# Causal masking of the short prompt-attention rows moved from TensorE into the VectorE row-maximum step

A Trainium2 kernel in raw Bass, reviewed for correctness before it was run.

## The reference

~~~python
import math
import jax, jax.numpy as jnp
from jax import lax
import numpy as np
D_MODEL = 1024
BATCH = 1
SEQ = 1024
DEPTH = 1
DEC_BATCH = 8
DEC_SEQ = 8
PAST_LEN = 2048
PAGE_SIZE = 128
N_HEADS = 8
NOPE_DIM = 64
ROPE_DIM = 32
V_HEAD = 64
Q_LORA = 384
KV_LORA = 256
ATTN_WIDTH = N_HEADS * V_HEAD
CONV_CH = 512
CONV_K = 31
IN_WIDTH = Q_LORA + KV_LORA + ROPE_DIM + 2 * CONV_CH
MIX_WIDTH = ATTN_WIDTH + CONV_CH
D_FF = ((8 * D_MODEL // 3 + 255) // 256) * 256
PLE_DIM = 256
ROPE_THETA = 10000.0
Q_BLOCK = 128
EPS = 1e-6
NEG_INF = -1e30
SCALE = 1.0 / math.sqrt(NOPE_DIM + ROPE_DIM)
kernel_name = "hymba_conformer_mla_decoder_step"
F32 = jnp.float32
def rms_norm(x, g):
    xf = x.astype(F32)
    y = xf * lax.rsqrt(jnp.mean(xf * xf, axis=-1, keepdims=True) + EPS)
    return (y * g.astype(F32)).astype(x.dtype)
def layer_norm(x, g, b):
    xf = x.astype(F32)
    mu = jnp.mean(xf, axis=-1, keepdims=True)
    var = jnp.mean(jnp.square(xf - mu), axis=-1, keepdims=True)
    y = (xf - mu) * lax.rsqrt(var + EPS) * g.astype(F32) + b.astype(F32)
    return y.astype(x.dtype)
def rope_tables(pos):
    inv = 1.0 / (ROPE_THETA ** (jnp.arange(0, ROPE_DIM, 2, dtype=F32) / ROPE_DIM))
    ang = pos.astype(F32)[:, None] * inv[None, :]
    return jnp.cos(ang), jnp.sin(ang)
def apply_rope(x, cos, sin):
    x1, x2 = jnp.split(x.astype(F32), 2, axis=-1)
    return jnp.concatenate([x1 * cos - x2 * sin, x2 * cos + x1 * sin], axis=-1).astype(x.dtype)
def mixer_inputs(h, pos, lp):
    z = h @ lp["w_in"]
    c_q, c_kv, k_pe, u = jnp.split(z, [Q_LORA, Q_LORA + KV_LORA, Q_LORA + KV_LORA + ROPE_DIM], axis=-1)
    c_q = rms_norm(c_q, lp["q_lora_norm"])
    q = (c_q @ lp["w_uq"]).reshape(*c_q.shape[:-1], N_HEADS, NOPE_DIM + ROPE_DIM)
    cos, sin = rope_tables(pos)
    q_nope = rms_norm(q[..., :NOPE_DIM], lp["q_nope_norm"])
    q_pe = apply_rope(rms_norm(q[..., NOPE_DIM:], lp["q_pe_norm"]), cos[:, None], sin[:, None])
    c_kv = rms_norm(c_kv, lp["kv_norm"])
    k_pe = apply_rope(rms_norm(k_pe, lp["k_pe_norm"]), cos, sin)
    return q_nope, q_pe, c_kv, k_pe, u
def expand_kv(c_kv, lp):
    k_nope = (c_kv @ lp["w_uk"]).reshape(*c_kv.shape[:-1], N_HEADS, NOPE_DIM)
    k_nope = rms_norm(k_nope, lp["k_nope_norm"])
    v = (c_kv @ lp["w_uv"]).reshape(*c_kv.shape[:-1], N_HEADS, V_HEAD)
    return k_nope, v
def attn_scores(q_nope, q_pe, k_nope, k_pe):
    s = jnp.einsum("bqhd,bkhd->bhqk", q_nope, k_nope).astype(F32)
    s = s + jnp.einsum("bqhr,bkr->bhqk", q_pe, k_pe).astype(F32)
    return s * SCALE
def attend_prompt(q_nope, q_pe, c_kv, k_pe, lp):
    B, T = q_nope.shape[:2]
    k_nope, v = expand_kv(c_kv, lp)
    kpos = jnp.arange(T)
    def block(i):
        s0 = i * Q_BLOCK
        qn = lax.dynamic_slice_in_dim(q_nope, s0, Q_BLOCK, axis=1)
        qp = lax.dynamic_slice_in_dim(q_pe, s0, Q_BLOCK, axis=1)
        sc = attn_scores(qn, qp, k_nope, k_pe)
        qpos = s0 + jnp.arange(Q_BLOCK)
        sc = jnp.where(kpos[None, :] <= qpos[:, None], sc, NEG_INF)
        p = jax.nn.softmax(sc, axis=-1)
        return jnp.einsum("bhqk,bkhd->bqhd", p.astype(v.dtype), v)
    o = lax.map(block, jnp.arange(T // Q_BLOCK))
    return jnp.moveaxis(o, 0, 1).reshape(B, T, ATTN_WIDTH)
def online_update(carry, sc, v):
    m, l, acc = carry
    m_new = jnp.maximum(m, jnp.max(sc, axis=-1))
    alpha = jnp.exp(m - m_new)
    p = jnp.exp(sc - m_new[..., None])
    l = l * alpha + jnp.sum(p, axis=-1)
    acc = acc * alpha[..., None] + jnp.einsum("bhqk,bkhd->bhqd", p, v.astype(F32))
    return (m_new, l, acc)
def attend_sample(q_nope, q_pe, c_kv, k_pe, cache_ckv, cache_kpe, page_table, layer, lp):
    Bd, Tq = q_nope.shape[:2]
    init = (jnp.full((Bd, N_HEADS, Tq), NEG_INF, F32),
            jnp.zeros((Bd, N_HEADS, Tq), F32),
            jnp.zeros((Bd, N_HEADS, Tq, V_HEAD), F32))
    def page_step(carry, pages):
        ckv = cache_ckv[layer, pages]
        kpe = cache_kpe[layer, pages]
        k_nope, v = expand_kv(ckv.astype(q_nope.dtype), lp)
        sc = attn_scores(q_nope, q_pe, k_nope, kpe.astype(q_pe.dtype))
        return online_update(carry, sc, v), None
    carry, _ = lax.scan(page_step, init, page_table.T)
    k_nope, v = expand_kv(c_kv, lp)
    sc = attn_scores(q_nope, q_pe, k_nope, k_pe)
    idx = jnp.arange(Tq)
    sc = jnp.where(idx[None, :] <= idx[:, None], sc, NEG_INF)
    m, l, acc = online_update(carry, sc, v)
    o = (acc / l[..., None]).astype(q_nope.dtype)
    return jnp.transpose(o, (0, 2, 1, 3)).reshape(Bd, Tq, ATTN_WIDTH)
def conv_mixer(u, conv_state, lp):
    a, g = jnp.split(u, 2, axis=-1)
    glu = a * jax.nn.sigmoid(g)
    xc = jnp.concatenate([conv_state.astype(glu.dtype), glu], axis=1)
    y = lax.conv_general_dilated(xc, lp["conv_w"][:, None, :].astype(glu.dtype), (1,), "VALID",
                                 dimension_numbers=("NWC", "WIO", "NWC"),
                                 feature_group_count=CONV_CH) + lp["conv_b"]
    y = jax.nn.silu(layer_norm(y, lp["conv_ln_g"], lp["conv_ln_b"]))
    return y, xc[:, -(CONV_K - 1):]
def layer_forward(x, pe, pos, conv_state, attend, lp):
    h = rms_norm(x, lp["norm_mix"])
    q_nope, q_pe, c_kv, k_pe, u = mixer_inputs(h, pos, lp)
    attn = attend(q_nope, q_pe, c_kv, k_pe)
    conv, new_conv = conv_mixer(u, conv_state, lp)
    mix = jnp.concatenate([rms_norm(attn, lp["norm_out_attn"]), rms_norm(conv, lp["norm_out_conv"])], axis=-1)
    x = x + mix @ lp["w_out"]
    h = rms_norm(x, lp["norm_ffn"])
    x = x + (jax.nn.silu(h @ lp["w_gate"]) * (h @ lp["w_up"])) @ lp["w_down"]
    x = x + jax.nn.sigmoid(rms_norm(x, lp["norm_ple"]) @ lp["w_ple_gate"]) * (pe @ lp["w_ple_proj"])
    return x, c_kv, k_pe, new_conv
def setup_inputs(seed: int = 0) -> dict:
    key = jax.random.key(seed)
    ks = iter(jax.random.split(key, 48))
    def nrm(shape, scale=1.0):
        return jax.random.normal(next(ks), shape, F32) * scale
    def gain(n):
        return 1.0 + nrm((DEPTH, n), 0.05)
    n_pages = PAST_LEN // PAGE_SIZE
    n_used = DEC_BATCH * n_pages
    n_pool = n_used + n_used // 4
    page_table = jax.random.permutation(next(ks), n_pool)[:n_used].reshape(DEC_BATCH, n_pages).astype(jnp.int32)
    return {
        "x_prompt": nrm((BATCH, SEQ, D_MODEL)),
        "x_sample": nrm((DEC_BATCH, DEC_SEQ, D_MODEL)),
        "cache_ckv": nrm((DEPTH, n_pool, PAGE_SIZE, KV_LORA)),
        "cache_kpe": nrm((DEPTH, n_pool, PAGE_SIZE, ROPE_DIM)),
        "state_conv": nrm((DEPTH, DEC_BATCH, CONV_K - 1, CONV_CH), 0.5),
        "page_table": page_table,
        "p_prompt": nrm((DEPTH, BATCH, SEQ, PLE_DIM)),
        "p_sample": nrm((DEPTH, DEC_BATCH, DEC_SEQ, PLE_DIM)),
        "norm_mix": gain(D_MODEL),
        "w_in": nrm((DEPTH, D_MODEL, IN_WIDTH), D_MODEL ** -0.5),
        "q_lora_norm": gain(Q_LORA),
        "w_uq": nrm((DEPTH, Q_LORA, N_HEADS * (NOPE_DIM + ROPE_DIM)), Q_LORA ** -0.5),
        "kv_norm": gain(KV_LORA),
        "w_uk": nrm((DEPTH, KV_LORA, N_HEADS * NOPE_DIM), KV_LORA ** -0.5),
        "w_uv": nrm((DEPTH, KV_LORA, N_HEADS * V_HEAD), KV_LORA ** -0.5),
        "q_nope_norm": gain(NOPE_DIM),
        "k_nope_norm": gain(NOPE_DIM),
        "q_pe_norm": gain(ROPE_DIM),
        "k_pe_norm": gain(ROPE_DIM),
        "conv_w": nrm((DEPTH, CONV_K, CONV_CH), CONV_K ** -0.5),
        "conv_b": nrm((DEPTH, CONV_CH), 0.02),
        "conv_ln_g": gain(CONV_CH),
        "conv_ln_b": nrm((DEPTH, CONV_CH), 0.02),
        "norm_out_attn": gain(ATTN_WIDTH),
        "norm_out_conv": gain(CONV_CH),
        "w_out": nrm((DEPTH, MIX_WIDTH, D_MODEL), MIX_WIDTH ** -0.5),
        "norm_ffn": gain(D_MODEL),
        "w_gate": nrm((DEPTH, D_MODEL, D_FF), D_MODEL ** -0.5),
        "w_up": nrm((DEPTH, D_MODEL, D_FF), D_MODEL ** -0.5),
        "w_down": nrm((DEPTH, D_FF, D_MODEL), D_FF ** -0.5),
        "norm_ple": gain(D_MODEL),
        "w_ple_gate": nrm((DEPTH, D_MODEL, D_MODEL), D_MODEL ** -0.5),
        "w_ple_proj": nrm((DEPTH, PLE_DIM, D_MODEL), PLE_DIM ** -0.5),
    }
def reference(x_prompt, x_sample, cache_ckv, cache_kpe, state_conv, page_table, p_prompt, p_sample,
              norm_mix, w_in, q_lora_norm, w_uq, kv_norm, w_uk, w_uv, q_nope_norm, k_nope_norm,
              q_pe_norm, k_pe_norm, conv_w, conv_b, conv_ln_g, conv_ln_b, norm_out_attn, norm_out_conv,
              w_out, norm_ffn, w_gate, w_up, w_down, norm_ple, w_ple_gate, w_ple_proj):
    B, T = x_prompt.shape[:2]
    Bd, Tq = x_sample.shape[:2]
    pos_prompt = jnp.arange(T)
    pos_sample = PAST_LEN + jnp.arange(Tq)
    zero_conv = jnp.zeros((B, CONV_K - 1, CONV_CH), x_prompt.dtype)
    xp, xs = x_prompt, x_sample
    ckv_p, kpe_p, conv_p, ckv_s, kpe_s, conv_s = [], [], [], [], [], []
    for i in range(DEPTH):
        lp = {
            "norm_mix": norm_mix[i], "w_in": w_in[i], "q_lora_norm": q_lora_norm[i], "w_uq": w_uq[i],
            "kv_norm": kv_norm[i], "w_uk": w_uk[i], "w_uv": w_uv[i], "q_nope_norm": q_nope_norm[i],
            "k_nope_norm": k_nope_norm[i], "q_pe_norm": q_pe_norm[i], "k_pe_norm": k_pe_norm[i],
            "conv_w": conv_w[i], "conv_b": conv_b[i], "conv_ln_g": conv_ln_g[i], "conv_ln_b": conv_ln_b[i],
            "norm_out_attn": norm_out_attn[i], "norm_out_conv": norm_out_conv[i], "w_out": w_out[i],
            "norm_ffn": norm_ffn[i], "w_gate": w_gate[i], "w_up": w_up[i], "w_down": w_down[i],
            "norm_ple": norm_ple[i], "w_ple_gate": w_ple_gate[i], "w_ple_proj": w_ple_proj[i],
        }
        att_p = lambda qn, qp, ckv, kpe, lp=lp: attend_prompt(qn, qp, ckv, kpe, lp)
        att_s = lambda qn, qp, ckv, kpe, lp=lp, i=i: attend_sample(qn, qp, ckv, kpe, cache_ckv, cache_kpe,
                                                                   page_table, i, lp)
        xp, c1, k1, v1 = layer_forward(xp, p_prompt[i], pos_prompt, zero_conv, att_p, lp)
        xs, c2, k2, v2 = layer_forward(xs, p_sample[i], pos_sample, state_conv[i], att_s, lp)
        ckv_p.append(c1); kpe_p.append(k1); conv_p.append(v1)
        ckv_s.append(c2); kpe_s.append(k2); conv_s.append(v2)
    return (xp, xs, jnp.stack(ckv_p), jnp.stack(kpe_p), jnp.stack(conv_p),
            jnp.stack(ckv_s), jnp.stack(kpe_s), jnp.stack(conv_s))
_drawn_inputs = setup_inputs
def setup_inputs(seed=0):
    import zlib
    import numpy as np
    out = dict(_drawn_inputs(seed))
    spreads = {}
    factors = {'q_pe_norm': 6.385,
     'conv_ln_b': 5.203,
     'norm_ple': 8.0,
     'q_nope_norm': 4.556,
     'k_nope_norm': 3.422}
    for name, (base, spread) in spreads.items():
        noise = np.random.default_rng([zlib.crc32(name.encode()), seed]).standard_normal(out[name].shape)
        drawn = base * np.exp(spread * noise) if base else spread * noise
        out[name] = __import__('jax').numpy.asarray(drawn.astype(out[name].dtype))
    for name, factor in factors.items():
        out[name] = (out[name] * factor).astype(out[name].dtype)
    return out
~~~

## The kernel before

This version passed the check below.

Parts that the change does not touch are left out, as marked.

~~~python
from contextlib import ExitStack, contextmanager
import numpy as np
import concourse.bass as bass
from concourse import mybir
P = 128
DM = 1024
SEQ = 1024
NSEQ, TQ = 8, 8
NS = NSEQ * TQ
PAST, PAGE = 2048, 128
NPAGE = PAST // PAGE
NH, DN, DR, DV = 8, 64, 32, 64
DQ = DN + DR
QL, KL = 384, 256
CC, CK = 512, 31
HIST = CK - 1
INW = QL + KL + DR + 2 * CC
DFF = 2816
PLE = 256
EPS = 1e-6
SCALE = 1.0 / float(np.sqrt(np.float32(DN + DR)))
NEG = -1e30
TILES = SEQ // P
NT = TILES + 1
NTOK = SEQ + NS
KC = DM // P
LC = KL // P
CCH = CC // P
HALF = 512
GROUPS = DFF // (2 * P)
KT = DFF // P // 2
DN_PRODUCTS = ["P1", "P6", "P7", "P5", "P4", "P3", "P2"]
DN_SAMPLE = {"P1": 0, "P2": 0, "P3": 1}
DN_STEPS = [step for p in DN_PRODUCTS for k in range(KT) for step in
            [(p, k)] + ([("B12", k)] if p == "P3" and k in (0, 2, 4, 6, 8) else []) + ([("B12", k + 1)] if p == "P3" and k == KT - 2 else [])]
DN_LEFT = {"P1": 0, "P2": 1, "P4": 2, "P5": 3, "P6": 4, "P7": 5, "P3": 6}
DN_RIGHT = {"P5": 0, "P7": 1, "P4": 2, "P6": 3}
DN_PLAIN = {"P1": (0, 0), "B12": (0, 1), "P2": (1, 0), "P3": (1, 1)}
DN_BANKS = {p: ((6, 7, 2, 5), (3, 4, 1, 0))[i % 2] for i, p in enumerate(DN_PRODUCTS)}
DN_S_BANK = {"P1": 0, "P3": 6, "P2": 3}
DN_ADDS = {"P1": [(0, 0), (0, 1), (1, 0), (1, 1)], "P6": [(0, 1), (1, 0), (1, 1)], "P7": [(1, 0), (1, 1)], "P5": [(0, 1), (1, 1)],
           "P4": [(1, 0)], "P3": [(0, 1)], "P2": [(0, 0)]}
DN_TILES = [(p, t) for p in DN_PRODUCTS for t in (["s"] if p in DN_SAMPLE else []) + list(range(4))]
DN_EVAC = {tile: i + 1 for i, tile in enumerate(DN_TILES)}
DN_DONE = {tile: i + 1 for i, tile in enumerate(tile for tile in DN_TILES if tile[1] != 3)}
DN_RING, DN_LEAD = 6, 3
STEPS = TILES * NH // 2
SPLITS = [(0, -1), (0, 1), (1, -1), (1, 1), (0, 0), (1, 0)]
SPLIT_FOR = {(1, 0): 2, (0, 0): 5, (1, 1): 4, (0, 1): 6}
PART_PAGES = (0, 4, 8)
STAT_PAGES = ((0, 4), (4, 8), (8, 12), (12, 14), (14, 16))
NSTAT = len(STAT_PAGES)
FIRST_TAP_PAGES = (0, 1, 2, 4, 5, 6, 8, 9, 10, 12, 13, 14)
TAP_PAGES = (4, 6, 8, 9, 9, 9, 10, 13, 14)
PART_LOADS = (4 * 16, (4 + NPAGE) * 16, 8 * 16)
HT = 64
NHT = NTOK // HT
PAIRS = DFF // P
TH = NTOK // 2
TC = TH // 2
KH = KC // 2
GATE_LOADS = 64
SUM_PARTS = {"a": (0, 224), "b": (224, 352), "c": (352, 480), "d": (480, TH)}
PARTS = {"A": (0, TC), "B": (TC, TH)}
PRODUCTS = ["P1", "P2", "P6", "P5", "P7", "P3", "P4"]
NP = len(PRODUCTS)
LEFT = {"P1": "A11", "P6": "S2", "P2": "A12", "P5": "S1", "P7": "S3", "P3": "S4", "P4": "A22"}
RIGHT = {"P1": "B11", "P6": "T2", "P2": "B21", "P5": "T1", "P7": "T3", "P3": "B22", "P4": "T4"}
PRODUCT_BANK = {"P1": 0, "P2": 2, "P6": 4, "P5": 6, "P7": 0, "P3": 2, "P4": 4}
FIRST_PRODUCTS = [(0, "P1"), (0, "P2"), (1, "P1"), (1, "P2"), (0, "P3"), (0, "P6"), (0, "P5"), (0, "P7"), (0, "P4"),
                  (1, "P6"), (1, "P5"), (1, "P7"), (1, "P3"), (1, "P4")]
FIRST_LEFT = [(0, "A11"), (0, "A12"), (0, "S2"), (1, "A11"), (1, "A12"), (0, "S4"), (0, "S1"), (0, "S3"), (0, "A22"),
              (1, "S2"), (1, "S1"), (1, "S3"), (1, "S4"), (1, "A22")]
FIRST_RESULTS = [(0, "C11"), (1, "C11"), (0, "U2"), (0, "V5"), (0, "C22"), (0, "U3"), (0, "C12"), (0, "C21"),
                 (1, "U2"), (1, "V5"), (1, "C22"), (1, "U3"), (1, "C12"), (1, "C21")]
RESULTS = ["C11", "U2", "V5", "C22", "U3", "C12", "C21"]
FIRST_SUMS = [(0, "S3"), (0, "S1"), (0, "S2"), (0, "S4"), (1, "S3"), (1, "S1"), (1, "S2"), (1, "S4")]
HIGH_B = ["B11A", "B11B", "B21A", "B21B", "B22A", "T2A", "B22B", "T2B", "T1A", "T1B", "T3A", "T3B", "T4A", "T4B"]
B_DVE = ["low B11A", "low B11B", "low B21A", "T1a", "T2a", "low B21B", "T1b", "T3a", "T2b", "T3b", "T4a",
         "T1c", "T2c", "T3c", "low B22A", "T1d", "T2d", "T3d", "low B22B", "T4b", "low T2A", "T4c", "T4d", "low T2B",
         "low T1A", "low T1B", "low T3A", "low T3B", "low T4A", "low T4B"]
LATW = QL + KL + DR
LAT = QL // P + LC
ZCOLS = ((0, QL), (QL, KL + DR))
GBLOCKS = [(0, 256), (256, 384), (640, 448)]
GTILES = [2, 5, NT]
UNITS = [(0, 0), (1, 0), (0, 1), (1, 1), (0, 2), (1, 2), (2, 0), (2, 1), (2, 2), (3, 0), (3, 1), (3, 2)]
NU = len(UNITS)
YQ = NSEQ // 4
QC = NH // 2 * TQ
CW = NH // 2 * DN + 2 * QC
WO_ORDER = [0, 1, 6, 7, 2, 3, 4, 5]
W_ORDER = ["gw0g", "gw0a", "gw1", "wl0", "wl1", "wl2", "wl3", "gw2", "gw3", "wq", "wk", "wv", "cw"] + [f"cq{b}" for b in range(NSEQ)] + [f"wo{k}" for k in WO_ORDER]
CHUNK_AFTER = [1, 4, 6]
SEQ_TILES = [TILES] + list(range(TILES))
OUT_TILES = [7, 6, 0, 1, 2, 3, 4, 5, TILES]
PLE_TILES = [2, 3, 4, 5, 0, 1, 6, TILES, 7]
WO_PAGE = dict(zip(WO_ORDER, (3, 4, 8, 10, 11, 13, 14)))
# ... lines 99 to 101 left out
ALU = mybir.AluOpType
ACT = mybir.ActivationFunctionType
AXX = mybir.AxisListType.X
COLS = {}
# ... lines 106 to 108 left out
NCOL = sum(k for _, k in COLS.values())
# ... lines 110 to 124 left out
def build(nc, A, O):
    ctx = ExitStack()
    with ctx:
        ctx.enter_context(nc.allow_non_contiguous_dma("weights by slices, gains broadcast"))
        def sb(name, shape, dt=F32):
            return ctx.enter_context(nc.sbuf_tensor(name, shape, dt))
        def sem(name):
            return ctx.enter_context(nc.semaphore(name))
# ... lines 133 to 137 left out
        def late(name, at, n, dt):
            with ExitStack() as places:
                if at:
                    places.enter_context(nc.sbuf_tensor(name + "_before", [P, at], F32))
                w = places.enter_context(nc.sbuf_tensor(name, [P, n], dt))
# ... lines 143 to 157 left out
        with nc.sbuf_tensor("prob_s", [P, 2, 512], F32) as prob_s:
# ... lines 159 to 172 left out
        with nc.sbuf_tensor("wo_hi7", [P, DM], F32R) as wo_hi7:
            pass
        w_uk = sb("w_uk", [P, LC, NH * DN])
        with nc.sbuf_tensor("wo_hi6", [P, DM], F32R) as wo_hi6:
# ... lines 177 to 179 left out
        with nc.sbuf_tensor("arena", [P, arena_cols], F32) as arena:
            pass
        def window(name, at, shape, dt):
            n = int(np.prod(shape))
            with ExitStack() as places:
                if at:
                    places.enter_context(nc.sbuf_tensor(name + "_before", [P, at], F32))
                w = places.enter_context(nc.sbuf_tensor(name, [P, n], dt))
# ... lines 188 to 217 left out
        R = Region(0)
# ... lines 219 to 222 left out
        R = Region(0)
# ... lines 224 to 226 left out
        R = Region(lo_at)
# ... lines 228 to 230 left out
        R = Region(scr_at)
# ... lines 232 to 238 left out
        R = Region(scr_at)
        tap_rows = R.take(CC)[0:CK, :]
        gain_rows = R.take(P)[0:NCOL, :]
        R = Region(y0_at)
# ... lines 243 to 247 left out
        R = Region(shared_end)
# ... lines 249 to 267 left out
        R = Region(ring_at)
# ... lines 269 to 274 left out
        R = Region(shared_end)
        mix_tok = R.take(NT, 2 * CC)
        attn_tok, conv_tok = mix_tok[:, :, 0:CC], mix_tok[:, :, CC:2 * CC]
        V = conv_tok
# ... lines 279 to 284 left out
        R = Region(b_keep_end - 2 * CC)
# ... lines 286 to 289 left out
        R = Region(b_keep_end)
# ... lines 291 to 294 left out
        R = Region(0)
# ... lines 296 to 301 left out
        R = Region(b_keep_end)
# ... lines 303 to 330 left out
        R = Region(lo_at + TILES * NH * P)
        ident_r = Region(y0_at - 2 * P).take_split("ident_r", P)[1]
        causal_r = Region(y0_at - P).take_split("causal_r", P)[1]
        prob = [R.take(SEQ), glu_s[:, :, :, :].rearrange("p a b c -> p (a b c)")[:, 0:SEQ]]
        spare = [TILES * NH * P, R.at, s_self_end + 2 * SEQ, kpe_end]
        assert TILES * NH * P + 512 <= lo_at and R.at + 512 <= y0_at - 2 * P and 2 * PT0 <= 2 * SEQ + 4 * 512 and PT0 <= 2 * SEQ and s_self_end + 2 * SEQ + 512 <= cw_end and kpe_end + 512 <= arena_cols
        R = Region(s_self_end)
        k_hi = [[R.take_split(f"k_hi1{hp}", SEQ) for hp in range(2)]]
        q_hi = [[[Region(spare[2 * hp + a]).take_split(f"q_hi1{hp}{a}", 512) for a in range(2)] for hp in range(2)]]
        R = Region(cw_end)
        k_hi.append([R.take_split(f"k_hi0{hp}", SEQ) for hp in range(2)])
        q_hi.append([[R.take_split(f"q_hi0{hp}{a}", 512) for a in range(2)] for hp in range(2)])
        oT = attn_tok[:, TILES, :]
        R = Region(0)
        x2 = R.take(NT, DM)
        assert R.at <= s_low_end
        R = Region(NT * DM)
        _, wo_hi01 = R.take_split("wo_hi01", 2, DM)
        assert R.at == s_low_end
        w_out = R.take_window("w_out", KC, DM)
        _, wo_lo_r = Region(s_low_end).take_split("wo_lo", KC, DM)
        w_out_end = R.at
        R = Region(w_out_end)
        raw_at = R.at
        w_raw = [R.take_window("w_raw0", 2, KC, P), R.take_window("w_raw1", 2, KC, P)]
        _, wo_hi23 = Region(w_out_end + 2 * DM).take_split("wo_hi23", 2, DM)
# ... lines 357 to 365 left out
        F = {}
# ... lines 367 to 369 left out
        R = Region(h_end)
# ... lines 371 to 374 left out
        R = Region(cw_end)
# ... lines 376 to 380 left out
        R = Region(kpe_end - NPAGE * DR)
        conv_n = R.take(CC)
        ln_b = R.take(CC)
        R = Region(cw_end - CC)
# ... lines 385 to 422 left out
        act_mid = nc.dram_tensor("act_mid", (KT, 7, P, HALF), F32).ap()
        act_s_mid = nc.dram_tensor("act_s_mid", (KT, 2, P, NS), F32).ap()
        wt_mid = nc.dram_tensor("wt_mid", (KT, 4, P, HALF), F32).ap()
        x_mid = nc.dram_tensor("x_mid", (P, 4, DM), F32).ap()
        SLOT = [OUT_TILES.index(t) for t in range(NT)]
        R = Region(s_low_end)
# ... lines 429 to 437 left out
        R = Region(b_keep_end + 3 * N2)
        sg = R.take(DM)
        R = Region(h_end)
        y_out = [R.take(DM), R.take(DM)]
        R = Region(act_at)
# ... lines 443 to 446 left out
        ps = ctx.enter_context(nc.psum_tensor("ps", [P, 8, 512], F32))
        S = {}
# ... lines 449 to 456 left out
        HD2 = DR // 2
        def unit_of(g, k):
            s = k % TILES
            return k // TILES, s, 7 - s // 2 if g else s // 2, s % 2
# ... lines 461 to 468 left out
        def long_count(k):
            return k + 1 + (k + 1) // 2
        def s_view(g, k):
            return ps[:, 2 * (k % 2):2 * (k % 2) + 2, :].rearrange("p a n -> p (a n)") if g else ps[:, 4, :]
        def prob_of(g, k):
            return prob[k % 2] if g else prob_s[:, k % 2, :]
        def nmax_of(g, k):
            _, _, i, hp = unit_of(g, k)
            return st(120 + 2 * i + hp)
        def sum_at(c, g, i=0, hp=0):
            return 136 + 16 * (c % 2) + 8 * g + 2 * (i % 4) + hp
        def pT_blocks(at, step, count):
# ... lines 481 to 502 left out
        KPE_AT = CW - QC
# ... lines 504 to 509 left out
        def nt_act(act, stage, n, src, rows, col, scratch):
            nc.scalar.activation(scratch[0:rows, :], src, ACT.Square,
                                 accum_out=st(col)[0:rows]).then_inc(s_(stage + "_sumsq"), 1)
        def nt_dve_mean(dve, stage, n, rows, col):
            dve.wait_ge(s_(stage + "_sumsq"), n)
            nc.vector.tensor_scalar(st(col + 1)[0:rows], st(col)[0:rows], 1.0 / DM, EPS, ALU.mult,
                                    ALU.add).then_inc(s_(stage + "_ms"), 1)
        def nt_dve_scale(dve, stage, n, src, rows, col, out):
            dve.wait_ge(s_(stage + "_rstd"), n)
# ... lines 519 to 538 left out
        OUT = (2, 6)
# ... lines 540 to 576 left out
        SLOT_PAGES = [PART_LOADS[i % 3] * (NSEQ // 2) + (16 if i % 3 == 2 else 0) for i in range(DN_RING)]
        PP_BANK = [4] + [2] * (NT - 1)
        X_BANK = [0, 4, 0, 6] + [0] * (NT - 4)
        CONST_BANK, GOUT_BANK, CT_BANK, QT_BANK, Q_BANK, K_BANK, V_BANK, KT_BANK = 6, 6, 6, 0, 2, 4, 5, 6
        Z_BANK = [4 - 2 * (t % 2) for t in range(TILES)] + [0]
        GLU_BANK = [2 + 2 * (j % 3) for j in range(NU)]
        block = ctx.enter_context(nc.Block())
        @block.sync
        def _(sp):
# ... lines 586 to 637 left out
            def load_ckv(b, s):
                for g in range(NPAGE):
                    sp.dma_start(pages[s][:, g, 0:KL], A["cache_ckv"][0, bass.ds(page_of(b, g), 1)].rearrange("a p n -> (a p) n"))\
                        .then_inc(s_(f"slot_loaded{3 * s + min(g // 4, 2)}"), 16)
            def load_kpe(b, s):
                for g in range(NPAGE):
# ... lines 644 to 806 left out
        def _(pool):
# ... lines 808 to 843 left out
            def stat_qk(i):
                r = rows_of(SEQ_TILES[i])
                pool.wait_ge(s_("qk_sums"), 2 * i + 1)
                ch.link(nc.gpsimd.tensor_tensor(st(132, 16)[0:r], st(108, 16)[0:r], eps_n[0:r, 0:16], ALU.add))
                power(st(156, 16)[0:r], st(132, 16)[0:r], 16).then_inc(s_("rstd_qk"), 1)
                pool.wait_ge(s_("qk_sums"), 2 * i + 2)
                ch.link(nc.gpsimd.tensor_tensor(st(148, 8)[0:r], st(124, 8)[0:r], eps_n[0:r, 16:24], ALU.add))
                power(st(172, 8)[0:r], st(148, 8)[0:r], 8).then_inc(s_("rstd_qk"), 1)
# ... lines 852 to 889 left out
            pool.wait_ge(s_("khr_ready"), NT)
            pool.wait_ge(s_("qkv_done"), QKV(TILES, 3))
            def set_page(s):
                ch.link(nc.gpsimd.memset(pages[s][:, :, KL:KL + 1], 1.0))
                nc.gpsimd.memset(pages[s][:, NPAGE, 0:KL], 0.0).then_inc(s_("page_set"), 1)
                pool.wait_ge(s_("page_set"), s + 1)
            pool.wait_ge(s_("ys_prod"), 4 * CCH)
            nc.gpsimd.memset(s_self[64:P, :, :, :], NEG).then_inc(s_("self_place"), 1)
            pool.wait_ge(s_("self_place"), 1)
            pool.wait_ge(s_("lat_stored"), 2 * NT * 16)
            nc.gpsimd.tensor_copy(ident_r, ident[:, :]).then_inc(s_("self_place"), 1)
            nc.gpsimd.tensor_copy(causal_r, causal[:, :]).then_inc(s_("self_place"), 1)
            pool.wait_ge(s_("self_place"), 3)
            def low_qk(c, p):
                hp, a = SPLITS[p]
                pool.wait_ge(s_("qk_high"), 6 * (c - 1) + p + 1)
                h = 2 * c + hp
                if a < 0:
                    v, hi = kT_lo_r[h][0:DQ, :], k_hi[(c + 1) % 2][hp][0]
                    raw = kT[:, h, :, :]
                else:
                    v, hi = qT_lo_r[h][0:DQ, a * 512:(a + 1) * 512], q_hi[(c + 1) % 2][hp][a][0]
                    raw = qT[:, h, 4 * a:4 * a + 4, :]
                nc.gpsimd.tensor_tensor(v, raw.rearrange("p t n -> p (t n)"), hi[0:DQ, :], ALU.subtract).then_inc(s_("qk_low"), 1)
            for c in range(1, NH // 2):
# ... lines 915 to 931 left out
            nc.gpsimd.memset(q_bd, 0.0).then_inc(s_("self_place"), 1)
            nc.gpsimd.tensor_tensor(ident2, ident[:, 0:NS], ident[:, NS:2 * NS], ALU.add).then_inc(s_("self_place"), 1)
            def ln_pool(n, rows):
                pool.wait_ge(s_("var_ready"), n)
# ... lines 936 to 1002 left out
        def _(act):
            ch = Chain(act, s_("act_own"))
            act.dma_start(g_mix, A["norm_mix"][0].partition_broadcast(P)).then_inc(s_("g_mix_loaded"), 16)
            def square_x(t):
                r = rows_of(t)
                act.wait_ge(s_(f"x_loaded{t % 4}"), 16 * (t // 4 + 1))
                if t >= 1:
                    act.wait_ge(s_("row_sumsq"), t)
                nc.scalar.activation(y0[0:r, :], x_in[t % 4][0:r, :], ACT.Square, accum_out=st(t)[0:r]).then_inc(s_("row_sumsq"), 1)
            def high_x(t):
                r = rows_of(t)
# ... lines 1014 to 1081 left out
            def square_z(i):
# ... lines 1083 to 1093 left out
                nc.scalar.activation(ps[0:r, d + 1, KL:KL + DR], ps[0:r, b + 1, KL:KL + DR], ACT.Square,
                                     accum_out=st(z + 2)[0:r]).then_inc(s_("row_sumsq"), 1)
            def high_c(i):
                t, r = SEQ_TILES[i], rows_of(SEQ_TILES[i])
# ... lines 1098 to 1124 left out
            def square_qk(i):
                r = rows_of(SEQ_TILES[i])
                act.wait_ge(s_("qkv_done"), QKV(i, 1))
                if i >= 1:
                    act.wait_ge(s_("qk_sums"), 2 * i - 1)
                nc.scalar.activation(sq_q[0:r, :, :], ps[0:r, Q_BANK:Q_BANK + 2, 0:QL], ACT.Square).then_inc(s_("sq_ready"), 1)
                act.wait_ge(s_("qkv_done"), QKV(i, 2))
                if i >= 1:
                    act.wait_ge(s_("qk_sums"), 2 * i)
                nc.scalar.activation(sq_k[0:r, :], ps[0:r, K_BANK, :], ACT.Square).then_inc(s_("sq_ready"), 1)
            def qT_copy(i):
# ... lines 1136 to 1138 left out
                dst = qT[:, :, t, :] if t < TILES else qT_s[:, :, :]
                nc.scalar.activation(dst, src, ACT.Copy, scale=gq_col[0:DQ, :]).then_inc(s_("qT_ready"), 1)
            def copy_qk(i):
                r = rows_of(SEQ_TILES[i])
# ... lines 1143 to 1176 left out
                h = 2 * c + hp
                if a < 0:
                    v, raw = k_hi[(c + 1) % 2][hp][1], kT[:, h, :, :]
                else:
                    v, raw = q_hi[(c + 1) % 2][hp][a][1], qT[:, h, 4 * a:4 * a + 4, :]
                nc.scalar.activation(v[0:DQ, :], raw.rearrange("p t n -> p (t n)"), ACT.Copy).then_inc(s_("qk_high"), 1)
            def expo(g, k):
                c, _, i, hp = unit_of(g, k)
                cols = (i + 1) * P
                act.wait_ge(s_("nmax_ready"), seq_of(g, k) + 1)
                if k >= 2:
                    act.wait_ge(s_("pt_done"), turned(g, k - 2))
                nc.scalar.activation(prob_of(g, k)[:, 0:cols], s_view(g, k)[:, 0:cols],
                                     ACT.Exp, bias=nmax_of(g, k), accum_out=st(sum_at(c, g, i, hp))).then_inc(s_("prob_ready"), 1)
            def out_copy(n):
                act.wait_ge(s_("out_done"), 4 * (n // 2) + (1, 3)[n % 2])
                nc.scalar.activation(oT, ps[:, 7 - n % 2, :], ACT.Copy).then_inc(s_("oT_ready"), 1)
            def long_copy(k):
                _, _, i, hp = unit_of(1, k)
                act.wait_ge(s_("pt_done"), turned(1, k))
                nc.scalar.activation(pT_long(hp, i), ps[:, 6, 0:(i - 3) * P].rearrange("p (j c) -> p j c", c=P), ACT.Copy).then_inc(s_("ptB_ready"), 1)
            def short_act(k):
                c, _, i, hp = unit_of(0, k)
                act.wait_ge(s_("pt_done"), turned(0, k))
                nc.scalar.activation(pT_short(c, hp, i), ps[:, 7, 0:(i + 1) * P].rearrange("p (j c) -> p j c", c=P), ACT.Copy).then_inc(s_("ptB_ready"), 1)
            def pair_out(c):
# ... lines 1203 to 1233 left out
            def soft_exp(b, s):
                act.wait_ge(s_("s_shift"), b + 1)
                nc.scalar.activation(p_tok, s_tok[s], ACT.Exp).then_inc(s_("ptok_ready"), 1)
            def high_pair(p):
                act.wait_ge(s_("ctr_done"), p + 1)
# ... lines 1239 to 1271 left out
            def centred_square(i):
                t, r = OUT_TILES[i], rows_of(OUT_TILES[i])
                act.wait_ge(s_("centred"), i + 1)
                if i >= 1:
                    act.wait_ge(s_("mix_sumsq"), i)
                nc.scalar.activation(c_scr[i][0:r, :], conv_n[0:r, :], ACT.Square, accum_out=st(24)[0:r]).then_inc(s_("var_sumsq"), 1)
                act.wait_ge(s_("var_sumsq"), i + 1)
                ch.link(nc.scalar.activation(c_scr[i][0:r, :], attn_tok[0:r, t, :], ACT.Square, accum_out=st(16)[0:r]))
# ... lines 1280 to 1285 left out
            def conv_silu(i):
# ... lines 1287 to 1289 left out
                nc.scalar.activation(c_scr[i][0:r, :], conv_n[0:r, :], ACT.Square,
                                     accum_out=st(17)[0:r]).then_inc(s_("mix_sumsq"), 1)
            def high_b(name):
                what, part = name[0:-1], name[-1]
# ... lines 1294 to 1296 left out
            def seq_act(b, s):
                for g in range(NPAGE):
                    n = NPAGE * b + g
                    if g % 2 == 0 and n // 2 + 1 < NPAGE * NSEQ // 2:
                        high_pair(n // 2 + 1)
                    if b == NSEQ - 1 and g == NPAGE - 1:
                        high_m(0, 0)
                        high_m(0, 1)
                    if g == 7 and b >= 1:
                        soft_exp(b - 1, 1 - s)
                    page_square(b, g)
                    if b == 0 and g in (0, 1):
                        act.wait_ge(s_("self_place"), 4)
                        for j in (2 * g, 2 * g + 1):
                            last = nc.scalar.activation(q_bd[j * DR:(j + 1) * DR, :, j, :].rearrange("p b (h q) -> p b h q", q=TQ),
                                                        qT_s[DN:DQ, :, :].rearrange("p h (b q) -> p b h q", q=TQ), ACT.Copy)
                        last.then_inc(s_("abs_ready"), 1)
                    if g % 4 == 1 and n >= 4:
                        kpe_copy(b if g > 1 else b - 1, g // 4 - 1 if g > 1 else 3)
                    if b == NSEQ - 1:
                        for k in (k for k in WO_PAGE if WO_PAGE[k] == g):
                            high_wo(k)
                        if g == 7:
                            centred_square(0)
                        if g == 9:
# ... lines 1322 to 1331 left out
            act.wait_ge(s_("yT_done"), 2)
            nc.scalar.activation(conv_tok[0:NS, TILES, :], ps[0:NS, O_BANK, :], ACT.Copy).then_inc(s_("yT_ready"), 1)
            for b in range(NSEQ):
                seq_act(b, b % 2)
# ... lines 1336 to 1526 left out
        def _(dve):
# ... lines 1528 to 1570 left out
            def sum_sample(i):
# ... lines 1572 to 1574 left out
                ch.link(nc.vector.reduce_sum(out, prod, AXX))
                nc.vector.tensor_scalar(out, out, gcol[:, c + COLS["conv_b"][0]:c + COLS["conv_b"][0] + 1], None, ALU.add).then_inc(s_("ys_summed"), 1)
            dve.wait_ge(s_("g_mix_loaded"), 16)
            scale_x(0)
# ... lines 1579 to 1677 left out
            def sums_q(i):
# ... lines 1679 to 1681 left out
                nc.vector.reduce_sum(st(108, NH)[r], sqh[:, :, 0:DN], AXX)
                nc.vector.reduce_sum(st(116, NH)[r], sqh[:, :, DN:DQ], AXX).then_inc(s_("qk_sums"), 1)
            def sums_k(i):
                r = slice(0, rows_of(SEQ_TILES[i]))
                dve.wait_ge(s_("sq_ready"), 2 * i + 2)
                nc.vector.reduce_sum(st(124, NH)[r], sq_k[r, :].rearrange("p (h d) -> p h d", d=DN), AXX).then_inc(s_("qk_sums"), 1)
            def rope_q(i):
                t, n = SEQ_TILES[i], rows_of(SEQ_TILES[i])
# ... lines 1690 to 1709 left out
            def last_qT():
                t = SEQ_TILES[NT - 1]
                dve.wait_ge(s_("qkT_done"), 2 * NT - 1)
                src = ps[0:DQ, QT_BANK:QT_BANK + 2, :].rearrange("p a (k c) -> p (a k) c", c=P)
                nc.vector.tensor_scalar(qT[:, :, t, :], src, gq_col[0:DQ, :], None, ALU.mult).then_inc(s_("qT_ready"), 1)
            dve.wait_ge(s_("z_done"), NT)
            sums_q(0)
# ... lines 1717 to 1730 left out
                if i + 1 < NT:
                    sums_q(i + 1)
                    sums_k(i + 1)
            last_qT()
            sum_sample(4 * CCH - 1)
            dve.wait_ge(s_("abs_done"), 2)
            nc.vector.tensor_tensor(s_self[0:NS, :, :, :].rearrange("p h b q -> p h (b q)"),
                                    ps[0:NS, 2, :].rearrange("p (h n) -> p h n", h=NH),
                                    self_mask[:, :].unsqueeze(1).to_broadcast([NS, NH, NS]), ALU.add).then_inc(s_("self_ready"), 1)
            dve.wait_ge(s_("self_ready"), 1)
            def row_max(g, k):
                dve.wait_ge(s_("scores_done"), seq_of(g, k) + 1)
                nc.vector.tensor_reduce(nmax_of(g, k), s_view(g, k)[:, 0:(unit_of(g, k)[2] + 1) * P], AXX, ALU.max, negate=True)\
                    .then_inc(s_("nmax_ready"), 1)
            def out_rows(n):
                c, g = n // 2, n % 2
                sums = st(sum_at(c, g), 8)
                dve.wait_ge(s_("out_done"), 4 * c + 2 * g + 2)
                ch.link(nc.vector.reciprocal(sums, sums))
                nc.vector.tensor_tensor(attn_tok[:, 4 * g:4 * g + 4, c * P:(c + 1) * P].rearrange("p t (h d) -> p t h d", d=DV),
                                        ps[:, 7, :].rearrange("p (t h d) -> p t h d", h=2, d=DV),
                                        sums.rearrange("p (t h) -> p t h", h=2).unsqueeze(3).to_broadcast([P, 4, 2, DV]),
                                        ALU.mult).then_inc(s_("o_evac"), 1)
            def wide_copy(k):
                _, _, i, hp = unit_of(1, k)
# ... lines 1756 to 1815 left out
            def quad(b, s, q):
# ... lines 1817 to 1820 left out
                nc.vector.tensor_tensor(s_tok[s][:, 4 * q:4 * q + 4, :], s_part.rearrange("p g h q -> p g (h q)"),
                                        ps[:, PE_BANK, 0:4 * NS].rearrange("p (g n) -> p g n", n=NS), ALU.add).then_inc(s_("sc_used"), 1)
            def last_quad(b, s):
                quad(b, s, 3)
# ... lines 1825 to 1842 left out
            def centre(i):
# ... lines 1844 to 1848 left out
                ch.link(nc.vector.tensor_scalar(st(5)[r], st(4)[r], 1.0 / CC, None, ALU.mult))
                nc.vector.tensor_scalar(conv_n[r, :], conv_tok[r, t, :], st(5)[r], None, ALU.subtract).then_inc(s_("centred"), 1)
            def variance(i):
                r = slice(0, rows_of(OUT_TILES[i]))
                dve.wait_ge(s_("var_sumsq"), i + 1)
                nc.vector.tensor_scalar(st(7)[r], st(24)[r], 1.0 / CC, EPS, ALU.mult, ALU.add).then_inc(s_("var_ready"), 1)
            def layer_norm(i):
                r = slice(0, rows_of(OUT_TILES[i]))
# ... lines 1857 to 1859 left out
                ch.link(nc.vector.scalar_tensor_tensor(conv_n[r, :], conv_n[r, :], st(6)[r], ln_g[r, :], ALU.mult, ALU.mult))
                nc.vector.tensor_tensor(conv_n[r, :], conv_n[r, :], ln_b[r, :], ALU.add).then_inc(s_("ln_ready"), 1)
            def mix_stat(i):
                r = slice(0, rows_of(OUT_TILES[i]))
                dve.wait_ge(s_("mix_sumsq"), i + 1)
                nc.vector.tensor_scalar(st(20, 2)[r], st(16, 2)[r], 1.0 / CC, EPS, ALU.mult, ALU.add).then_inc(s_("msm_ready"), 1)
            def mix_scale(i):
                t, r = OUT_TILES[i], slice(0, rows_of(OUT_TILES[i]))
# ... lines 1868 to 1912 left out
            def seq_dve(b, s, prev):
                for g in range(NPAGE):
# ... lines 1915 to 1925 left out
                    for g0, g1 in STAT_PAGES:
                        if g == g1 - 1:
                            dve.wait_ge(s_("ksum_done"), NPAGE * b + g + 1)
                            nc.vector.tensor_scalar(ms_k[:, g0:g1, :], ms_k[:, g0:g1, :], 1.0, DN * EPS,
                                                    ALU.mult, ALU.add).then_inc(s_("msk_ready"), 1)
                    if g in (7, 11):
                        quad(b, s, q - 1)
# ... lines 1933 to 2045 left out
            low_b("T2B")
            def result(out, bank, add):
                nc.vector.tensor_tensor(two(out), bank_pair(bank), two(add), ALU.add).then_inc(s_("c_done"), 1)
            def times_22(n, s):
                dve.wait_ge(s_("silu_done"), n)
# ... lines 2051 to 2121 left out
            def act_sums(g):
                halves = [act_v[s][:, 0:SEQ].rearrange("p (a n) -> p a n", n=HALF) for s in range(2)]
                dve.wait_ge(s_("act_ready"), 2 * g + 2)
                dve.wait_ge(s_("mid_stored"), 32 * g + 16)
                nc.vector.tensor_tensor(act_sum[:, 0, :], halves[0][:, 1, :], halves[1][:, 1, :], ALU.add).then_inc(s_("sum_ready"), 1)
                nc.vector.tensor_tensor(act_sum[:, 2, :], halves[0][:, 0, :], halves[0][:, 1, :], ALU.subtract).then_inc(s_("sum_ready"), 1)
                dve.wait_ge(s_("sum_ready"), 8 * g + 1)
# ... lines 2129 to 2140 left out
            def sample_split(h):
# ... lines 2142 to 2146 left out
                nc.vector.tensor_tensor(as_r[h][:, :, NS:P], as_raw[h], as_r[h].bitcast(F32)[:, :, 0:NS], ALU.subtract).then_inc(s_("sum_ready"), 1)
            def pair_dve(g, s, last, early=False):
                def low_next(i):
                    if last:
# ... lines 2151 to 2204 left out
            def last_act_sums():
                halves = [act_v[s][:, 0:SEQ].rearrange("p (a n) -> p a n", n=HALF) for s in range(2)]
                dve.wait_ge(s_("act_ready"), PAIRS)
                dve.wait_ge(s_("mid_stored"), 32 * KT - 16)
                nc.vector.tensor_tensor(act_sum[:, 0, :], halves[0][:, 1, :], halves[1][:, 1, :], ALU.add).then_inc(s_("sum_ready"), 1)
                nc.vector.tensor_tensor(act_sum[:, 2, :], halves[0][:, 0, :], halves[0][:, 1, :], ALU.subtract).then_inc(s_("sum_ready"), 1)
                dve.wait_ge(s_("sum_ready"), 8 * KT - 1)
# ... lines 2212 to 2230 left out
            def gated(j, h, count):
# ... lines 2232 to 2234 left out
                ch.link(nc.vector.tensor_tensor(sg[r, w], sg[r, w], ps[r, 5 + h[0]:6 + h[-1], :].rearrange("p a n -> p (a n)"), ALU.mult))
                nc.vector.tensor_tensor(y_out[s][r, w], sg[r, w], x2[r, t, w], ALU.add).then_inc(s_("y_ready"), 1)
            def add_block(p, t, half, n):
                tile, w = OUT_TILES[4 * half + t], slice(n * HALF, (n + 1) * HALF)
                return nc.vector.tensor_tensor(x2[:, tile, w], x2[:, tile, w], ps[:, DN_BANKS[p][t], :], ALU.add)
            def add_sample(p):
                rows, w = slice(0, NS), slice(DN_SAMPLE[p] * HALF, (DN_SAMPLE[p] + 1) * HALF)
                dve.wait_ge(s_("dn_done"), DN_DONE[p, "s"])
                ch.link(nc.vector.tensor_tensor(x2[rows, TILES, w], x2[rows, TILES, w], ps[rows, DN_S_BANK[p], :], ALU.add))
                nc.vector.tensor_tensor(x2[rows, TILES, w], x2[rows, TILES, w], ps[NS:P, DN_S_BANK[p], :], ALU.add).then_inc(s_("dn_evac"), 1)
            def add_tile(p, t, part):
                if t < 3:
# ... lines 2247 to 2286 left out
            for j, t in enumerate(PLE_TILES):
# ... lines 2288 to 2292 left out
                if t == TILES:
                    dve.wait_ge(s_("pg_done"), j + 1)
                    dve.wait_ge(s_("y_ready"), j)
                    ch.link(nc.vector.tensor_copy(sg[0:NS, :], ps[NS:P, 3:5, :].rearrange("p a n -> p (a n)")))
                    nc.vector.tensor_tensor(sg[0:NS, :], sg[0:NS, :], ps[0:NS, 3:5, :].rearrange("p a n -> p (a n)"), ALU.add).then_inc(s_("s_done"), 1)
                if j + 1 < NT:
                    part_h4(j + 1, 0)
# ... lines 2300 to 2310 left out
        def _(pe):
# ... lines 2312 to 2336 left out
            def turn_side():
# ... lines 2338 to 2341 left out
                last.then_inc(s_("side_turned"), 1)
            def high_first(j, u, between=(), behind=(), side=False):
                c, b = UNITS[j]
                at, n = GBLOCKS[b]
# ... lines 2346 to 2516 left out
            def scores(g, k):
                c, s, i, hp = unit_of(g, k)
                h = 2 * c + hp
                if k >= 1 + g:
                    pe.wait_ge(s_("prob_ready"), seq_of(g, k - 1 - g) + 1)
                if c >= 1 and s < 2:
                    pe.wait_ge(s_("qk_low"), 6 * (c - 1) + SPLIT_FOR[(g, s)])
                for a in range(0, i + 1, 4):
                    b = min(a + 4, i + 1)
                    out = s_view(g, k)[:, a * P:b * P]
                    plain = c == 0
                    if plain:
                        last = mm(out, qT[:, h, i, :], kT[:, h, a:b, :].rearrange("p t n -> p (t n)"), start=True, stop=b <= i)
                    else:
                        q = (q_hi[(c + 1) % 2][hp][g][1][0:DQ, (i % 4) * P:(i % 4 + 1) * P], qT_lo_r[h][0:DQ, i * P:(i + 1) * P])
                        kh_r = k_hi[(c + 1) % 2][hp][1][0:DQ, a * P:b * P]
                        mm(out, q[0], kh_r, start=True, stop=False)
                        mm(out, q[0], kT_lo_r[h][0:DQ, a * P:b * P], start=False, stop=False)
                        last = mm(out, q[1], kh_r, start=False, stop=b <= i)
                    if b > i:
                        last = mm(s_view(g, k)[:, i * P:(i + 1) * P], ident_r, causal_r, start=False, stop=True)
                last.then_inc(s_("scores_done"), 1)
            def wide_T(k):
                c, s, i, hp = unit_of(1, k)
                pe.wait_ge(s_("prob_ready"), seq_of(1, k) + 1)
                if k >= 1:
                    pe.wait_ge(s_("ptA_ready"), wide_count(k - 1))
                    pe.wait_ge(s_("ptB_ready"), long_count(k - 1))
                if s == 0 and c >= 1:
                    pe.wait_ge(s_("oT_ready"), 2 * c)
                for j in range(i + 1):
                    last = tr(ps[:, 5 + j // 4, (j % 4) * P:(j % 4 + 1) * P], prob_of(1, k)[:, j * P:(j + 1) * P], ident[:, :])
# ... lines 2549 to 2551 left out
            def short_T(k):
                c, s, i, hp = unit_of(0, k)
                pe.wait_ge(s_("prob_ready"), seq_of(0, k) + 1)
                if s == 0 and c >= 1:
                    pe.wait_ge(s_("o_evac"), 2 * c)
# ... lines 2557 to 2653 left out
            def kpe_scores(b, q):
# ... lines 2655 to 2658 left out
                pe.wait_ge(s_("kpT_ready"), 4 * b + q + 1)
                mm(ps[:, PE_BANK, 0:4 * NS], kpeT, q_bd[:, b, :, :].rearrange("p g n -> p (g n)"), start=True, stop=True).then_inc(s_("sc_done"), 1)
            def m_T(i):
                r = rows_of(OUT_TILES[i])
# ... lines 2663 to 2720 left out
            def max_T(b):
                pe.wait_ge(s_("mpart_ready"), b + 1)
                mm(ps[0:NS, O_BANK, 0:P], m_part, ident[:, :], start=True, stop=True).then_inc(s_("max_done"), 1)
            def max_B(b):
                pe.wait_ge(s_("mrow_ready"), b + 1)
                mm(ps[:, O_BANK, P:P + NS], m_row[0:NS, :], ident[0:NS, 0:NS], start=True, stop=True).then_inc(s_("max_done"), 1)
            def pv(b, s):
                pe.wait_ge(s_("ptok_ready"), b + 1)
# ... lines 2729 to 2866 left out
            for i, (p, k) in enumerate(DN_STEPS):
# ... lines 2868 to 2875 left out
                if p == "P2" and k == 0:
                    dn_product(p, k, s)
                    pe.wait_ge(s_("sum_ready"), 8 * KT + (4 if DN_PLAIN[p][0] else -2))
                    pe.wait_ge(s_("dn_evac"), DN_EVAC["P3", 0])
                    dn_sample(p, DN_PLAIN[p][0] * KT + k, s, 1, True, False).then_inc(s_("prod_done"), 1)
                    continue
                if p in DN_SAMPLE:
# ... lines 2883 to 2939 left out
_INS = ["x_prompt", "x_sample", "cache_ckv", "cache_kpe", "state_conv", "page_table", "p_prompt", "p_sample",
# ... lines 2941 to 2943 left out
_OUTS = [(1, SEQ, DM), (NSEQ, TQ, DM), (1, 1, SEQ, KL), (1, 1, SEQ, DR), (1, 1, HIST, CC),
         (1, NSEQ, TQ, KL), (1, NSEQ, TQ, DR), (1, NSEQ, HIST, CC)]
def rope_rows():
    pos = np.concatenate([np.arange(SEQ), np.tile(PAST + np.arange(TQ), NSEQ)]).astype(np.float32)
# ... lines 2948 to 2950 left out
def kernel(**inputs):
# ... lines 2952 to 2957 left out
    for name in _INS:
        a = _np.ascontiguousarray(inputs[name])
        arrays[f"in_{name}"] = a
        args[name] = nc.dram_tensor(f"in_{name}", a.shape, _mybir.dt.from_np(a.dtype), kind="ExternalInput").ap()
    arrays["in_rope"] = rope_rows()
    args["rope"] = nc.dram_tensor("in_rope", arrays["in_rope"].shape, _mybir.dt.float32, kind="ExternalInput").ap()
    outs = [nc.dram_tensor(f"out_{i}", shape, _mybir.dt.float32, kind="ExternalOutput").ap() for i, shape in enumerate(_OUTS)]
# ... lines 2965 to 2968 left out
~~~

## The change

For query tiles 0 to 3 (`g == 0`), the scores no longer receive the causal mask through an extra `ident_r` by `causal_r` matmul. VectorE adds a mask tile in the instruction that already finds the row maximum, writes the negated masked scores back to PSUM, and leaves the negated maximum in `nmax`. ScalarE then applies `Exp` with `scale=-1.0` for those rows. The mask is three blocks of zeros followed by the causal block, built once by GpSimd in the idle row `conv_tok[:, TILES, :]`, so one matmul per short unit disappears from TensorE.

~~~diff
--- before.py
+++ after.py
@@ -340,8 +340,9 @@
         R = Region(cw_end)
         k_hi.append([R.take_split(f"k_hi0{hp}", SEQ) for hp in range(2)])
         q_hi.append([[R.take_split(f"q_hi0{hp}{a}", 512) for a in range(2)] for hp in range(2)])
         oT = attn_tok[:, TILES, :]
+        short_mask = conv_tok[:, TILES, :]
         R = Region(0)
         x2 = R.take(NT, DM)
         assert R.at <= s_low_end
         R = Region(NT * DM)
@@ -898,9 +899,12 @@
             pool.wait_ge(s_("self_place"), 1)
             pool.wait_ge(s_("lat_stored"), 2 * NT * 16)
             nc.gpsimd.tensor_copy(ident_r, ident[:, :]).then_inc(s_("self_place"), 1)
             nc.gpsimd.tensor_copy(causal_r, causal[:, :]).then_inc(s_("self_place"), 1)
-            pool.wait_ge(s_("self_place"), 3)
+            pool.wait_ge(s_("qk_sums"), 2 * NT)
+            ch.link(nc.gpsimd.memset(short_mask[:, 0:3 * P], 0.0))
+            nc.gpsimd.tensor_copy(short_mask[:, 3 * P:4 * P], causal[:, :]).then_inc(s_("self_place"), 1)
+            pool.wait_ge(s_("self_place"), 4)
             def low_qk(c, p):
                 hp, a = SPLITS[p]
                 pool.wait_ge(s_("qk_high"), 6 * (c - 1) + p + 1)
                 h = 2 * c + hp
@@ -1185,10 +1189,10 @@
                 cols = (i + 1) * P
                 act.wait_ge(s_("nmax_ready"), seq_of(g, k) + 1)
                 if k >= 2:
                     act.wait_ge(s_("pt_done"), turned(g, k - 2))
-                nc.scalar.activation(prob_of(g, k)[:, 0:cols], s_view(g, k)[:, 0:cols],
-                                     ACT.Exp, bias=nmax_of(g, k), accum_out=st(sum_at(c, g, i, hp))).then_inc(s_("prob_ready"), 1)
+                nc.scalar.activation(prob_of(g, k)[:, 0:cols], s_view(g, k)[:, 0:cols], ACT.Exp, scale=1.0 if g else -1.0,
+                                     bias=nmax_of(g, k), accum_out=st(sum_at(c, g, i, hp))).then_inc(s_("prob_ready"), 1)
             def out_copy(n):
                 act.wait_ge(s_("out_done"), 4 * (n // 2) + (1, 3)[n % 2])
                 nc.scalar.activation(oT, ps[:, 7 - n % 2, :], ACT.Copy).then_inc(s_("oT_ready"), 1)
             def long_copy(k):
@@ -1305,9 +1309,9 @@
                     if g == 7 and b >= 1:
                         soft_exp(b - 1, 1 - s)
                     page_square(b, g)
                     if b == 0 and g in (0, 1):
-                        act.wait_ge(s_("self_place"), 4)
+                        act.wait_ge(s_("self_place"), 5)
                         for j in (2 * g, 2 * g + 1):
                             last = nc.scalar.activation(q_bd[j * DR:(j + 1) * DR, :, j, :].rearrange("p b (h q) -> p b h q", q=TQ),
                                                         qT_s[DN:DQ, :, :].rearrange("p h (b q) -> p b h q", q=TQ), ACT.Copy)
                         last.then_inc(s_("abs_ready"), 1)
@@ -1739,8 +1743,16 @@
                                     self_mask[:, :].unsqueeze(1).to_broadcast([NS, NH, NS]), ALU.add).then_inc(s_("self_ready"), 1)
             dve.wait_ge(s_("self_ready"), 1)
             def row_max(g, k):
                 dve.wait_ge(s_("scores_done"), seq_of(g, k) + 1)
+                if g == 0:
+                    if k == 0:
+                        dve.wait_ge(s_("self_place"), 4)
+                    cols = (unit_of(g, k)[2] + 1) * P
+                    row = s_view(g, k)[:, 0:cols]
+                    nc.vector.tensor_tensor_reduce(out=row, in0=row, in1=short_mask[:, 4 * P - cols:4 * P], scale=-1.0, scalar=3e38,
+                                                   op0=ALU.add, op1=ALU.min, accum_out=nmax_of(g, k)).then_inc(s_("nmax_ready"), 1)
+                    return
                 nc.vector.tensor_reduce(nmax_of(g, k), s_view(g, k)[:, 0:(unit_of(g, k)[2] + 1) * P], AXX, ALU.max, negate=True)\
                     .then_inc(s_("nmax_ready"), 1)
             def out_rows(n):
                 c, g = n // 2, n % 2
@@ -2525,16 +2537,16 @@
                     b = min(a + 4, i + 1)
                     out = s_view(g, k)[:, a * P:b * P]
                     plain = c == 0
                     if plain:
-                        last = mm(out, qT[:, h, i, :], kT[:, h, a:b, :].rearrange("p t n -> p (t n)"), start=True, stop=b <= i)
+                        last = mm(out, qT[:, h, i, :], kT[:, h, a:b, :].rearrange("p t n -> p (t n)"), start=True, stop=b <= i or g == 0)
                     else:
                         q = (q_hi[(c + 1) % 2][hp][g][1][0:DQ, (i % 4) * P:(i % 4 + 1) * P], qT_lo_r[h][0:DQ, i * P:(i + 1) * P])
                         kh_r = k_hi[(c + 1) % 2][hp][1][0:DQ, a * P:b * P]
                         mm(out, q[0], kh_r, start=True, stop=False)
                         mm(out, q[0], kT_lo_r[h][0:DQ, a * P:b * P], start=False, stop=False)
-                        last = mm(out, q[1], kh_r, start=False, stop=b <= i)
-                    if b > i:
+                        last = mm(out, q[1], kh_r, start=False, stop=b <= i or g == 0)
+                    if b > i and g == 1:
                         last = mm(s_view(g, k)[:, i * P:(i + 1) * P], ident_r, causal_r, start=False, stop=True)
                 last.then_inc(s_("scores_done"), 1)
             def wide_T(k):
                 c, s, i, hp = unit_of(1, k)
~~~

## The check

The check is the build for the chip, then a run in the instruction-level simulator with its race detector on. The run must end, and the outputs must be finite and agree with the reference within bounds. The ways it can end:

A. it passes
B. a data race: two accesses to the same memory (SBUF, PSUM or DRAM) that nothing orders, a PSUM bank conflict among them
C. a semaphore race: a wait that different increments can meet, or an increment or clear that is not ordered with a wait and can change what the wait sees
D. deadlock or hang: instructions wait on each other for ever, whether the build finds the cycle, the simulator stops, or the run times out
E. NaN or inf turns up in an output or on the way
F. wrong values: finite, but they differ from the reference by more than the check allows
G. a read of memory that was never written or still holds another tile's data, or an access out of bounds
H. the build refuses the kernel: no space, an operand or instruction that the hardware rules do not allow, or a check of the builder such as low-precision accumulation
I. the chip stops the program with an error

## The review, before the run

**Arithmetic.** The new call stores `-(s + mask)` and accumulates with `min` from 3e38, so `nmax` is `-max(s + mask)`. `Exp` with `scale=-1.0` and that bias gives `exp(s + mask - max)`, as before. This needs `scale` to act on the result of `op0`. If it acted on `in0` alone, masked entries would win the minimum and the values would be wrong. No use of `tensor_tensor_reduce` appears in the shown "before" code, so build acceptance is also a small risk. With `NEG = -1e30` every value stays finite and below 3e38.

**Mask indexing.** For `g == 0`, `i = s // 2` is 0 to 3 and `cols = (i + 1) * P`. The slice `short_mask[:, 4 * P - cols:4 * P]` ends with the causal block and has `i` zero blocks before it. At `i = 0` it is the causal block alone, and at `i = 3` it is the whole tile. Both writes cover 128 partitions and all 512 columns, so nothing unwritten is read. The row layout matches the old identity matmul.

**Matmul flags.** For `g == 0` the loop runs once with `b = i + 1 > i`. `stop=b <= i or g == 0` therefore closes the group in both branches. `last` is that matmul, so `scores_done` still counts one per unit. For `g == 1` nothing changes.

**PSUM bank 4.** TensorE writes it, and VectorE now reads and writes it after `scores_done`. ScalarE reads it after `nmax_ready`, and the next `scores(0, k)` waits on `prob_ready` of unit `k - 1`. One engine holds the bank at a time. The operands are fp32 with one PSUM input and one SBUF input, which the Trainium skill's PSUM page permits.

**`nmax` columns.** `120 + 2 * i + hp` gives the same addresses as before, under the same ordering.

**`short_mask` before its write.** The row is the tail of `mix_tok`, and `Region(b_keep_end - 2 * CC)` appears to overlay it. The new `pool.wait_ge(s_("qk_sums"), 2 * NT)` covers square scratch there: ScalarE writes it, VectorE reads it, and VectorE then increments. The total is two per tile, so 2 * NT is reached. `stat_qk` already waits up to that count, so no cycle appears. The earlier waits on `khr_ready`, `qkv_done` and `lat_stored` cover more. The hidden layout could still place another live buffer there.

**`short_mask` during and after use.** `V = conv_tok` aliases it. Sample values cannot be needed later, because ScalarE overwrites `conv_tok[0:NS, TILES, :]` before the page loop. That copy follows the prompt `expo` calls in ScalarE's order, and each of those waited on `nmax_ready`, so it follows every mask read. `oT` is the other half of the row.

**`self_place` counts.** GpSimd alone is seen to increment it.
- `s_self` is 1, `ident_r` 2, `causal_r` 3, the mask 4, `q_bd` 5 and `ident2` 6.
- The `memset` goes through `ch.link`, so count 4 covers both mask writes.
- VectorE waits for 4 at `k == 0`, and program order covers later units.
- ScalarE's wait for `q_bd` moves from 4 to 5, correctly.
- `ident2` was 5 and is now 6. A hidden wait for 5 would now be one step early. A use after page softmax would still be ordered through later GpSimd statistics, because this code relies on a later increment implying earlier completion (see `sums_q`).

**Deadlock.** Between counts 3 and 4 GpSimd waits only on past VectorE work and, through `ch.link`, on its own `memset`. VectorE's new wait therefore adds no cycle.

**Least trusted place.** The renumbering of `self_place` where `ident2` is consumed, followed by the aliasing of `conv_tok[:, TILES, :]`.

A 0.67, B 0.11, C 0.02, D 0.02, E 0.01, F 0.07, G 0.02, H 0.07, I 0.01

Forecast: A

## The result

The version passed the check. It also gave the right result on a Trainium2 chip.

## Which parts matter

Each of these was run through the same check:

- the change without its part at lines 902 to 902 (from `pool.wait_ge(s_("self_place"), 3)`) of the kernel before: deadlocked ("DeadlockException: Deadlock detected! / simulate(): machine quiescent with 49 timeline(s) still parked — deadlock: /   core 0 I-11958: parked on DeviceAcquire { device: Engine { engine: PE, component: WAIT_STAGE }, role: OTHER, parts: DeviceParts { mask: 65535, mode: 0 } }")
- the change without its part at lines 1189 to 1190 (from `nc.scalar.activation(prob_of(g, k)[:, 0:cols], s_view(g, k)[:, 0:cols]`) of the kernel before: produced NaN or inf ("NonfiniteError: dt.float32@ps_set+2048:[[4096, 128], [1, 128]]_acted has 8128 nonfinite elements, 49.609375%")
- the change without its part at lines 2529 to 2536 (from `last = mm(out, qT[:, h, i, :], kT[:, h, a:b, :].rearrange("p t n -> p `) of the kernel before: passed the check

## Why

**Sign and mask.** `row_max` for `g == 0` stores the negated masked row in PSUM, and `expo` undoes the sign with `scale=1.0 if g else -1.0`. The run without the new `expo` lines shows that the second half is needed once the first is in. It reports 8128 nonfinite elements at `ps_set+2048:[[4096, 128], [1, 128]]`.

Offset 2048 is 4 * 512, so this is bank 4, the short score bank. The shape 128 by 128 is a row with `cols = P`. The strict upper triangle of such a block has 128 * 127 / 2 = 8128 elements, the number of masked entries. That fits masked entries standing in PSUM near +1e30, which `Exp` without the minus sign turns into inf.

It also settles whether `scale=-1.0` acts on the sum or on `in0` alone. In the second case masked entries would stand near -1e30 and would not overflow. In the full version the same entries become `exp` of about -1e30, which is zero, and 3e38 lies above every stored value, so `min` picks the negated maximum.

**Mask columns.** `short_mask[:, 4 * P - cols:4 * P]` always ends with the causal block. A slice from column 0 would give zeros on the diagonal block for `i` below 3 and let later keys in (not run).

**The fourth `self_place` increment.** VectorE waits for 4 before the first short row, and GpSimd's mask copy gives the fourth increment. In the run without the GpSimd part, `q_bd`'s `memset` becomes the fourth.

In GpSimd's code that `memset` stands after the loop over `c` that follows `low_qk`. `low_qk` waits on `qk_high`, which ScalarE gives. For a short unit, ScalarE's `expo` waits on the `nmax_ready` increment that VectorE gives only after its wait for 4.

If ScalarE's `qk_high` work stands behind a short `expo`, the circle is closed: VectorE waits for GpSimd, GpSimd for ScalarE, and ScalarE for VectorE. The run did deadlock. The message as printed names one of 49 parked timelines, at the PE's wait stage, and the ScalarE call order is left out above, so this circle is an inference.

**Mask before and after use.** GpSimd first waits for `qk_sums` at `2 * NT`, which two increments per tile reach, and the `memset` is chained before the copy. The later ScalarE write to `conv_tok[0:NS, TILES, :]` is safe if it follows the short `expo` calls, since each of those waits on `nmax_ready`. No race was reported. The `qk_sums` wait was left out only together with the mask writes, so its own need is not shown.

**Renumbered wait.** ScalarE writes into `q_bd`, whose `memset` is now increment 5, and its wait moved from 4 to 5. Left at 4, that wait would no longer cover the `memset`; whether anything else orders the two is not shown (not run).

**Bank 4.** `scores_done` releases it to VectorE, `nmax_ready` to ScalarE, and `prob_ready` of unit `k - 1` back to TensorE.

**TensorE part.** With the old matmul lines kept, the check still passes. The mask is then added twice, about -2e30, which is finite and still gives zero. Dropping the `ident_r` matmul saves work and is not needed for the values.

**Not settled.** Which other buffers overlay `conv_tok[:, TILES, :]`, how `ident2`'s reader is ordered now that its increment is 6, and what the changed `stop` flag does alone.

## On a chip

This version also gave the right result on a Trainium2 chip, so the simulator pass was confirmed in that run. A pass alone would leave the chip's own timing open: the Trainium skill's PSUM page says that two engines in one bank and quadrant at once are not arbitrated but raise an error, and in bank 4 the code keeps them apart by `scores_done`, `nmax_ready` and `prob_ready`.

## The review in hindsight

The forecast was right. The deciding steps were the sign chain through `nmax` and `Exp`, and the numbered list of `self_place` increments with the moved wait for `q_bd`. The review named the condition that `scale` must act on the result of `op0` and left it open. The run without the `expo` lines now answers it, because, of the two readings, the negated sum gives inf in the 8128 masked places and the negated `in0` does not.

One step was firmer than its support. "That copy follows the prompt `expo` calls in ScalarE's order" rests on calls that are left out above; the position of the definitions alone does not show it. The doubts over `ident2` and the overlay were stated as doubts and turned out harmless.

The review treated removing the mask matmul mainly through its `stop` flags. It did not say that keeping that matmul would also pass the check, which the third run shows.

## What to carry to other kernels

When a step starts to store a value with its sign turned, find every reader of that buffer and check that each turns it back; here the run with one reader unchanged reported 8128 nonfinite elements, the masked count of one block. When an increment is put into the middle of a counted semaphore, list all increments in code order, renumber the later waits, and check that the increment a wait now means is not one that stands behind the waiter's own work. When work moves to another engine, keep apart the parts that make the result right and the part that only saves time: here the check still passed with the old mask matmul kept.
